# A change to a kernel

A Trainium2 kernel in Tile. Each change is traced through the code before it is run; then its result is given, and at the end why.

## The inputs

From the reference program:

~~~python
D_MODEL = 1024
BATCH = 1
SEQ = 512
DEPTH = 2
HEAD_DIM = 64
A_Q_HEADS = 8
A_KV_HEADS = 2
A_GROUP = A_Q_HEADS // A_KV_HEADS
A_WINDOW = 128
A_BLOCK = 128
B_HEADS = 8
GRID_W = 64
NA_KH = 8
NA_KW = 16
RET_HEADS = 8
RET_DK = D_MODEL // RET_HEADS
RET_DV = 2 * D_MODEL // RET_HEADS
RET_CHUNK = 128
D_FF = 4 * D_MODEL
N_EVEN = (DEPTH + 1) // 2
N_ODD = DEPTH // 2
EVEN_SPLITS = (A_Q_HEADS * HEAD_DIM, A_KV_HEADS * HEAD_DIM, A_KV_HEADS * HEAD_DIM,
               B_HEADS * HEAD_DIM, B_HEADS * HEAD_DIM, B_HEADS * HEAD_DIM)
EVEN_IN = sum(EVEN_SPLITS)
EVEN_MIX = (A_Q_HEADS + B_HEADS) * HEAD_DIM
ODD_SPLITS = (RET_HEADS * RET_DK, RET_HEADS * RET_DK, RET_HEADS * RET_DV, RET_HEADS * RET_DV)
ODD_IN = sum(ODD_SPLITS)
ODD_MIX = RET_HEADS * RET_DV
RMS_EPS = 1e-6
GN_EPS = 1e-5
kernel_name = 'hybrid_swa_natten_retention_encoder'
_drawn_inputs = setup_inputs
def setup_inputs(seed: int = 0) -> dict:
    key = jax.random.key(seed)
    ks = jax.random.split(key, 20)
    f32 = jnp.float32
    def nrm(k, shape, scale):
        return jax.random.normal(k, shape, f32) * scale
    def gain(k, shape):
        return 1.0 + 0.02 * jax.random.normal(k, shape, f32)
    hr = jnp.arange(RET_HEADS, dtype=f32)
    gamma = 1.0 - 2.0 ** (-5.0 - hr)
    base_logit = jnp.log(gamma) - jnp.log1p(-gamma)
    return {
        'x': nrm(ks[0], (BATCH, SEQ, D_MODEL), 1.0),
        'attn_norm_e': gain(ks[1], (N_EVEN, D_MODEL)),
        'w_in_e': nrm(ks[2], (N_EVEN, D_MODEL, EVEN_IN), D_MODEL ** -0.5),
        'q_norm_a': gain(ks[3], (N_EVEN, HEAD_DIM)),
        'k_norm_a': gain(ks[4], (N_EVEN, HEAD_DIM)),
        'sink_a': nrm(ks[5], (N_EVEN, A_Q_HEADS), 0.5),
        'q_norm_b': gain(ks[6], (N_EVEN, HEAD_DIM)),
        'k_norm_b': gain(ks[7], (N_EVEN, HEAD_DIM)),
        'rpb_b': nrm(ks[8], (N_EVEN, B_HEADS, 2 * NA_KH - 1, 2 * NA_KW - 1), 0.02),
        'w_out_e': nrm(ks[9], (N_EVEN, EVEN_MIX, D_MODEL), EVEN_MIX ** -0.5),
        'ret_norm_o': gain(ks[10], (N_ODD, D_MODEL)),
        'w_in_o': nrm(ks[11], (N_ODD, D_MODEL, ODD_IN), D_MODEL ** -0.5),
        'decay_fwd_o': base_logit[None] + nrm(ks[12], (N_ODD, RET_HEADS), 0.05),
        'decay_bwd_o': base_logit[None] + nrm(ks[13], (N_ODD, RET_HEADS), 0.05),
        'ret_gn_o': gain(ks[14], (N_ODD, ODD_MIX)),
        'w_out_o': nrm(ks[15], (N_ODD, ODD_MIX, D_MODEL), ODD_MIX ** -0.5),
        'mlp_norm': gain(ks[16], (DEPTH, D_MODEL)),
        'w_mlp_in': nrm(ks[17], (DEPTH, D_MODEL, D_FF), D_MODEL ** -0.5),
        'w_mlp_out': nrm(ks[18], (DEPTH, D_FF, D_MODEL), D_FF ** -0.5),
    }
def setup_inputs(seed=0):
    import zlib
    import numpy as np
    out = dict(_drawn_inputs(seed))
    spreads = {}
    factors = {'attn_norm_e': 6.672,
     'q_norm_a': 8.0,
     'k_norm_a': 8.0,
     'sink_a': 8.0,
     'q_norm_b': 8.0,
     'k_norm_b': 8.0,
     'rpb_b': 8.0,
     'ret_norm_o': 3.334,
     'ret_gn_o': 22.415,
     'mlp_norm': 7.427}
    for name, (base, spread) in spreads.items():
        noise = np.random.default_rng([zlib.crc32(name.encode()), seed]).standard_normal(out[name].shape)
        drawn = base * np.exp(spread * noise) if base else spread * noise
        out[name] = __import__('jax').numpy.asarray(drawn.astype(out[name].dtype))
    for name, factor in factors.items():
        out[name] = (out[name] * factor).astype(out[name].dtype)
    return out
~~~

## The kernel

This version passes the check below. Parts that the changes do not touch are left out, as marked.

~~~python
from contextlib import ExitStack
import numpy as np
import concourse.bass as bass
import concourse.tile as tile
from concourse import mybir
from concourse._compat import with_exitstack
F32 = mybir.dt.float32
F32R = mybir.dt.float32r
AF = mybir.ActivationFunctionType
ALU = mybir.AluOpType
PSUM = bass.MemoryType.PSUM
DRAM = bass.MemoryType.DRAM
P = 128
S = 512
D = 1024
KT = D // P
DFF = 4096
NB = S // P
HD = 64
RMS_EPS = 1e-6
GN_EPS = 1e-5
BIG = 1e30
V_ATTN, V_RET, V_MLP, V_GN, V_QA, V_KA, V_QB, V_KB = 0, 8, 16, 32, 48, 49, 50, 51
N_VEC = 52
# ... lines 25 to 43 left out
):
# ... lines 45 to 47 left out
    V = nc.vector
    G = nc.gpsimd
    consts = ctx.enter_context(tc.tile_pool(name="consts", bufs=1))
    resid = ctx.enter_context(tc.tile_pool(name="resid", bufs=1))
    wpool = ctx.enter_context(tc.tile_pool(name="wpool", bufs=2))
    stat = ctx.enter_context(tc.tile_pool(name="stat", bufs=1))
    psum = ctx.enter_context(tc.tile_pool(name="psum", bufs=1, space=PSUM))
    dram = ctx.enter_context(tc.tile_pool(name="dram", bufs=1, space=DRAM))
    def acc():
        return psum.tile([P, 512], F32, tag="acc", bufs=4, name="acc")
    def aux():
        return psum.tile([P, 512], F32, tag="aux", bufs=4, name="aux")
    ident = consts.tile([P, P], F32, name="ident")
    nc.scalar.dma_start(ident, ident_d)
    ones_r = consts.tile([P, P], F32R, name="ones_r")
    V.memset(ones_r[:].bitcast(F32), 1.0)
    gv = consts.tile([P, N_VEC], F32, name="gv")
    nc.scalar.dma_start(gv, vecs)
    hb = consts.tile([P, 24], F32, name="hb")
    nc.gpsimd.dma_start(hb, heads.partition_broadcast(P))
    idle = aux()
    for _ in range(8):
        mm(idle[:, :P], ones_r, ones_r, start=True, stop=True)
    isl = consts.tile([P, 8], F32, name="isl")
    for h in range(8):
        G.memset(isl[:, h : h + 1], 2.0 ** (h + 1))
    gq = consts.tile([P, 2], F32, name="gq")
    V.tensor_scalar(gq[:, 0:1], gv[:, V_QA : V_QA + 1], -0.125, None, op0=ALU.mult)
    V.tensor_scalar(gq[:, 1:2], gv[:, V_QB : V_QB + 1], -0.125, None, op0=ALU.mult)
    nsink = consts.tile([P, 8], F32, name="nsink")
    V.tensor_scalar(nsink, hb[:, 0:8], -1.0, None, op0=ALU.mult)
    rstd_c = consts.tile([P, 8], F32, name="rstd_c")
    consts.tile([P, 80], F32, name="filler")
    def after(ins, before):
        tc.add_manual_dep(
            ins,
            before.name,
            mybir.DependencyInfo(mybir.DependencyClass.NoSync, mybir.DependencyReason.DATA),
            reason="issue order",
        )
    def rsqrt_small(dst, v, n, pool):
        l = pool.tile([P, n], F32, tag=f"rq_l{n}", bufs=2, name="rq_l")
        act(l, v, AF.Ln)
        r0 = pool.tile([P, n], F32, tag=f"rq_r{n}", bufs=2, name="rq_r")
        act(r0, l, AF.Exp, scale=-0.5)
        t = pool.tile([P, n], F32, tag=f"rq_t{n}", bufs=2, name="rq_t")
        V.tensor_tensor(t, v, r0, op=ALU.mult)
        V.tensor_tensor(t, t, r0, op=ALU.mult)
        V.scalar_tensor_tensor(t, t, 3.0, r0, op0=ALU.subtract, op1=ALU.mult)
        V.tensor_scalar(dst, t, -0.5, None, op0=ALU.mult)
    LOAD = -1.0
    turn = [0]
    def load_w(srcs, kc, ahead=60, pieces=1, behind=None):
        raw = wpool.tile([P, 1024], F32, tag="wraw", bufs=3, name="wraw")
# ... lines 102 to 117 left out
        hi = wpool.tile([P, 1024], F32R, tag="whi", bufs=2, name="whi")
        lo = wpool.tile([P, 1024], F32R, tag="wlo", bufs=2, name="wlo")
# ... lines 120 to 137 left out
        return hv, lv
    def proj_a(w, r0, nk, c0, xs, evac):
        ps = [acc(), acc()]
        chunks = {}
        def weights(kb):
            if kb not in chunks:
                rows = slice(r0 + kb * P, r0 + min(kb + 4, nk) * P)
                chunks[kb] = load_w([w[rows, c0 : c0 + 256]], 4)
            return chunks[kb]
# ... lines 147 to 153 left out
        for m in range(2):
            evac(m, ps[m])
    def proj_b_items(srcs, ncols, xs, evac):
        ps, chunk = [], {}
        kc = 1024 // 512
        items = []
        def load(kb):
            chunk[kb] = load_w([s[kb * P : (kb + kc) * P, :] for s in srcs], kc, 20)
        def piece(kb, t):
# ... lines 163 to 179 left out
        return items
    def proj_a_items(w, r0, nk, c0, xs, evac):
        ps, chunk = [], {}
        items = []
        def load(kb):
            rows = slice(r0 + kb * P, r0 + min(kb + 4, nk) * P)
            chunk[kb] = load_w([w[rows, c0 : c0 + 256]], 4, 20)
# ... lines 187 to 203 left out
        return items
    def proj_b(srcs, ncols, xs, evac, pre=None, post=None, mid=None):
        ps = [acc() for _ in range(NB)]
        first = None
        kc = 1024 // 512
        def products(kb, k, t, hi, lo):
            xh, xl = xs[kb + k]
            lh = xh[:, t * P : (t + 1) * P]
            ll = xl[:, t * P : (t + 1) * P]
            o = ps[t][:, :ncols]
            mm(o, lh, hi[:, k, :ncols], start=kb + k == 0, stop=False)
            mm(o, lh, lo[:, k, :ncols], start=False, stop=False)
            mm(o, ll, hi[:, k, :ncols], start=False, stop=kb + k == KT - 1)
# ... lines 217 to 242 left out
    xT = [resid.tile([P, S], F32, tag=f"xT{d}", name=f"xT{d}") for d in range(KT)]
    def new_xg():
        return [
            (
                resid.tile([P, S], F32R, tag=f"xh{d}", name=f"xh{d}"),
                resid.tile([P, S], F32R, tag=f"xl{d}", name=f"xl{d}"),
            )
            for d in range(KT)
        ]
    def split_gain(dst, src, gain):
        h, l = dst
        return (
            act(h, src, AF.Copy, scale=gain),
            V.scalar_tensor_tensor(l, src, gain, h.bitcast(F32), op0=ALU.mult, op1=ALU.subtract),
        )
    class Norm:
        def __init__(self, vec):
            self.vec = vec
            self.xg = new_xg()
            self.sum = stat.tile([P, S], F32, tag="sqsum", name="sqsum")
            self.n = 0
        def add(self, d):
            split_gain(self.xg[d], xT[d], gv[:, self.vec + d : self.vec + d + 1])
            if self.n == 0:
                act(self.sum, xT[d], AF.Square)
            else:
                sq = stat.tile([P, S], F32, tag="sq", bufs=2, name="sq")
                act(sq, xT[d], AF.Square)
                (G if self.vec == V_MLP else V).tensor_tensor(self.sum, self.sum, sq, op=ALU.add)
            self.n += 1
        def rows(self):
            pb = aux()
            h = stat.tile([P, S], F32R, tag="rstd_b", name="sum_h")
            l = stat.tile([P, S], F32R, tag="sq", bufs=2, name="sum_l")
# ... lines 277 to 280 left out
            v = stat.tile([P, S], F32, tag="sq", bufs=2, name="nv")
            V.tensor_scalar(v, pb, 1.0 / D, RMS_EPS, op0=ALU.mult, op1=ALU.add)
            r = stat.tile([P, S], F32, tag="rstd_b", name="rstd_b")
            t = stat.tile([P, S], F32, tag="sq", bufs=2, name="nt")
# ... lines 285 to 291 left out
    def cols(row):
        pc = aux()
        for t in range(NB):
            nc.tensor.transpose(
                pc[:, 2 * t : 2 * t + 2], row[0:2, t * P : (t + 1) * P], ident[0:2, 0:2]
            )
        V.tensor_copy(rstd_c, pc[:, 0:8])
        return rstd_c
    def even_mixer(next_norm):
        es = ExitStack()
        pool = es.enter_context(tc.tile_pool(name="even", bufs=1))
        tiny = es.enter_context(tc.tile_pool(name="even_tiny", bufs=1))
        xg = new_xg()
        scr_v = [dram.tile([S, P], F32, name=f"scr_v{i}") for i in range(4)]
        def qk_unit(dtype=F32R):
            return pool.tile([P, 2, S], dtype, tag="qk", bufs=10, name="qk")
# ... lines 308 to 336 left out
        def keep_x(d0):
            nc.scalar.copy(xT[d0], held[d0])
            V.tensor_copy(xT[d0 + 1], held[d0 + 1])
        mixa_f = pool.tile([P, 4, S], F32, name="mixa_f")
        rstd = tiny.tile([P, NB], F32, name="rstd")
        def token_norms():
            ssq = tiny.tile([P, 4, NB], F32, name="ssq")
# ... lines 344 to 357 left out
            v = tiny.tile([P, NB], F32, name="ssv")
            V.tensor_scalar(v, ssq[:, 0], 1.0 / D, RMS_EPS, op0=ALU.mult, op1=ALU.add)
            rsqrt_small(rstd, v, NB, tiny)
        dist = pool.tile([P, 384], F32, name="dist")
        mask = pool.tile([P, 768], F32, name="mask")
        marks = []
        class HeadNorm:
            def __init__(self, raw, dsts, extra=None):
                self.raw, self.dsts, self.extra = raw, dsts, extra
                self.nh = sum(2 if lo is None else 1 for _, _, lo, _ in dsts)
                self.qn = {}
                self.ss = tiny.tile([P, NB, 6], F32, tag="ss", bufs=2, name="ss")
            def add(self, t):
                nh = self.nh
                sq = pool.tile([P, 8, HD], F32, tag="qn", bufs=3, name="qsq")
                r3 = self.raw[:, t, : nh * HD].rearrange("p (h d) -> p h d", h=nh)
                act(sq[:, :nh], r3, AF.Square)
                V.tensor_reduce(
                    self.ss[:, t, :nh], sq[:, :nh], axis=mybir.AxisListType.X, op=ALU.add
                )
            def finish(self, order):
                nh, extra = self.nh, self.extra
                self.rs = tiny.tile([P, NB, nh], F32, tag=f"rs{nh}", bufs=2, name="rs")
                v = tiny.tile([P, NB, nh], F32, tag=f"sv{nh}", bufs=2, name="sv")
# ... lines 382 to 391 left out
            def scale(self, j):
                h = sum(2 if d[2] is None else 1 for d in self.dsts[:j])
                n = 2 if self.dsts[j][2] is None else 1
                qn = pool.tile([P, 8, HD], F32, tag="qn", bufs=3, name="qn")
# ... lines 396 to 437 left out
        def raw_tile():
            return pool.tile([P, NB, 384], F32, tag="raw", bufs=1, name="raw")
        def v_split(h, l, raw, eng=V):
            nc.scalar.copy(h, raw)
            eng.tensor_tensor(l, raw, h.bitcast(F32), op=ALU.subtract)
        k_a = (qk_unit(), qk_unit())
        q_a = [qk_unit() for _ in range(4)]
        va = pool.tile([P, NB, 2, 2, HD], F32R, name="va")
        gqa, gka = gq[:, 0:1], gv[:, V_KA : V_KA + 1]
        gqb, gkb = gq[:, 1:2], gv[:, V_KB : V_KB + 1]
        def head_dsts(g, unit, nb):
            return [(g, unit, None, nb)]
        def key_dsts(g, unit, nb):
            return [(g, unit[0][:, e], unit[1][:, e], nb) for e in range(2)]
# ... lines 452 to 454 left out
        def ev_a0(t, ps):
# ... lines 456 to 467 left out
            )
        def store_v(i, raw, t):
            scr = scr_v[i][:].rearrange("(b r c) f -> r b c f", b=8, r=8)
            for r in range(2):
                nc.sync.dma_start(scr[2 * t + r], raw[r * HD : (r + 1) * HD, t, 256:384])
# ... lines 473 to 478 left out
        def ev_a1(t, ps):
            marks.append(
                act(raw_a1[:, t], ps[:, :384], AF.Copy, scale=rstd[:, t : t + 1]).ins
            )
            store_v(0, raw_a1, t)
            norm_a1.add(t)
            if t == NB - 1:
                places["a1"] = norm_a1.finish(range(2))
        def scores(ps, bias, scale, init, nm, sm, dst):
            V.tensor_tensor_reduce(
                out=dst,
                in0=ps,
                in1=bias,
                op0=ALU.add,
                op1=ALU.min,
                scale=scale,
                scalar=init,
                accum_out=nm,
            )
            act(dst, dst, AF.Exp, bias=nm, scale=-1.0, accum_out=sm)
        def small(tag):
            return tiny.tile([P, 4], F32, tag=tag, bufs=4, name=tag)
        def normalise(p, r, i):
            if i % 2:
                act(p, p, AF.Copy, scale=r)
            else:
                V.tensor_scalar(p, p, r, None, op0=ALU.mult)
        def p_tile():
            return pool.tile([P, 384], F32, tag="p", bufs=8, name="p")
        def pt_split(pt, n):
            h = pool.tile([P, 512], F32R, tag="pth", bufs=3, name="pth")
            l = pool.tile([P, 512], F32R, tag="ptl", bufs=3, name="ptl")
            nc.scalar.copy(h[:, :n], pt[:, :n])
            V.tensor_tensor(l[:, :n], pt[:, :n], h[:, :n].bitcast(F32), op=ALU.subtract)
            return h, l
        def pv_mm(o, v, ph, pl, start, stop, chain=None):
            v = v.rearrange("p a d -> p (a d)")
            a = mm(o, v, ph, start=start, stop=False, skip_group_check=True)
            b = mm(o, v, pl, start=False, stop=stop, skip_group_check=True)
            if chain is not None:
                for i in (a, b):
                    if chain:
                        after(i.ins, chain[-1])
                    chain.append(i.ins)
        def o_sum(dst, e, lo, hi):
            nc.scalar.copy(dst, lo if e == 0 else hi)
            V.tensor_tensor(dst, hi if e == 0 else lo, dst, op=ALU.add)
        class Window:
            def __init__(self, kv, n):
                self.kv, self.n = kv, n
                self.k0, self.k1 = max(n - 1, 0), min(n + 2, NB)
            def prepare(self):
                pass
            def front(self):
# ... lines 533 to 591 left out
        KEYS = (slice(0, 192), slice(64, 320), slice(192, 448), slice(320, 512))
        BIAS = ((0, 0), (1, 0), (1, 0), (2, 64))
        edges = {}
        for hl in range(2):
            for n in (0, 3):
                edges[hl, n] = pool.tile([P, 256], F32, name=f"edge{hl}{n}")
                G.memset(edges[hl, n], 0.0)
        class Pair:
            def __init__(self, i):
                self.i = i
# ... lines 602 to 604 left out
                def ev(t, ps):
                    if t == 0:
                        self.raw = raw_tile()
                        self.q, self.k = qk_unit(), (qk_unit(), qk_unit())
                        dsts = head_dsts(gqb, self.q, 4) + key_dsts(gkb, self.k, 8)
                        self.norm = HeadNorm(self.raw, dsts)
                    act(self.raw[:, t, :n], ps[:, :n], AF.Copy, scale=rstd[:, t : t + 1])
                    if i < 3:
                        store_v(i + 1, self.raw, t)
                    self.norm.add(t)
                    if t == NB - 1:
                        places[i] = self.norm.finish(range(3))
                cols = (768 + c, 1280 + c, 1920 + c)[: n // P]
                return proj_b_items([w_in_e[:, b : b + P] for b in cols], n, xg, ev)
            def load(self):
                i = self.i
                self.v = pool.tile([P, 4, 2, 2, HD], F32R, tag="v", bufs=2, name="v")
                vp = stat.tile([P, S], F32, tag="rstd_b", name="vp")
                vu = vp[:].rearrange("p (b f) -> p b f", f=P)
                scr = scr_v[i]
                nc.sync.dma_start(
                    vu[:, 0:3], scr[HD : 7 * HD, :].rearrange("(b p) f -> p b f", p=P)
                )
                nc.sync.dma_start(vu[:HD, 3], scr[7 * HD :, :])
                nc.sync.dma_start(vu[HD:, 3], scr[:HD, :])
                vv = self.v[:].rearrange("p b h a d -> p (b h) a d")
                v_split(vv[:, :, 0], vv[:, :, 1], vp[:].rearrange("p (x d) -> p x d", d=HD), G)
                self.rpb = pool.tile([P, 8, 112], F32, tag="rpbt", bufs=2, name="rpbt")
                for k in range(8):
                    src = bass.AP(
                        tensor=rpb.tensor,
                        offset=rpb.offset + k * 512 + i * 128,
                        ap=[[512, 8], [1, 16], [1, 112]],
                    )
                    with tc.issue_after(marks[-1]):
                        nc.scalar.dma_start(self.rpb[:, k], src)
                self.mixf = stat.tile([P, S], F32, tag="sq", bufs=2, name="mixf")
        class Head:
            def __init__(self, pair, hl):
                self.pair, self.hl = pair, hl
            def prepare(self):
                hl = self.hl
                if hl == 0:
                    self.pair.load()
                rv = self.pair.rpb[:, ::-1, hl * 64 : hl * 64 + 48][:, :, ::-1]
                self.bias = []
                for m0, j, b0, b1 in ((16, 0, 0, 3), (8, 1, 0, 4), (0, 2, 1, 4)):
                    nb = pool.tile([P, 256], F32, tag="nb", bufs=5, name="nb")
                    G.tensor_tensor(
                        nb[:].rearrange("p (b k c) -> p b k c", b=4, k=8)[:, b0:b1],
                        mask[:, j * 256 : (j + 1) * 256].rearrange(
                            "p (b k c) -> p b k c", b=4, k=8
                        )[:, b0:b1],
                        rv[:, :, m0 + 8 * b0 : m0 + 8 * b1].rearrange(
                            "p k (b c) -> p b k c", b=b1 - b0
                        ),
                        op=ALU.subtract,
                    )
                    self.bias.append(nb)
# ... lines 664 to 723 left out
        def ev_add(d0, final):
            def ev(m, ps):
                d = d0 + m
                V.tensor_tensor(xT[d], xT[d], ps, op=ALU.add)
                if final:
                    next_norm().add(d)
            return ev
        pairs = [Pair(i) for i in range(4)]
        mix = []
        waiting, ready = [], set(range(4))
        def split_window():
            mix.extend(new_xg())
            for k in range(4):
                v_split(mix[k][0], mix[k][1], mixa_f[:, k, :], V)
            for i in waiting:
                split_pair(i)
        def split_pair(i):
            if mix:
                v_split(mix[4 + i][0], mix[4 + i][1], pairs[i].mixf)
                ready.add(4 + i)
            else:
                waiting.append(i)
        placed = {}
        def scale_item(key, j):
            return (0.0, lambda: places[key][j][0]())
        def place_item(key, j):
            def f():
                places[key][j][1]()
                placed[key] = placed.get(key, 0) + 1
            return (0.43, f)
        def insert(items, key, n, at, step, lead):
            for j in range(n):
                items.insert(min(at - lead, len(items)), scale_item(key, j))
                at += 1
                items.insert(min(at, len(items)), place_item(key, j))
                at += step + 1
            return items
        place_at = ((7, 1, 6), (8, 1, 4), (9, 2, 5), (7, 1, 5), (9, 1, 6), (10, 2, 5))
# ... lines 762 to 778 left out
        def pump(us):
            sent[0] += us
            while fill and sent[0] > 0:
                if len(fill[0]) > 2 and fill[0][2] not in ready:
                    break
                cost, f = fill.pop(0)[:2]
                f()
                sent[0] -= max(cost, 0.0)
        def advance(it):
            return next(it, "end") != "end"
# ... lines 789 to 793 left out
        fronts, backs = [], []
        step = 0
        while step < len(units) * 6 or backs:
            i, j = step // 6, step % 6
            if j == 0 and i < len(units):
                key, n = needs[i]
                while placed.get(key, 0) < n or (i == 4 and placed.get("a1", 0) < 2):
                    sent[0] = 0.0
                    pump(0.1)
                if i == 0:
                    sent[0] = 0.0
                if i + 1 < len(units):
                    units[i + 1].prepare()
                fronts.append(units[i].front())
            rate = rates[min(i, len(units))]
            fronts = [f for f in fronts if advance(f)]
            pump(rate)
            i, j = (step - 6) // 6, (step - 6) % 6
            if j == 0 and 0 <= i < len(units):
                backs.append((i, units[i].back()))
            for b in list(backs):
                if not advance(b[1]):
                    backs.remove(b)
                    if b[0] >= 9 and b[0] % 2 == 1:
                        split_pair((b[0] - 9) // 2)
            pump(rate)
            step += 1
        sent[0] = 0.0
        pump(1e9)
        for d in range(0, KT, 2):
            proj_a(w_out_e, 6 * P, 2, d * P, mix[6:], ev_add(d, True))
        es.close()
    def store(w, hid, pool):
        rows = {}
        def turn(kb):
            t = kb // 2
            for half in range(2):
                pt = aux()
                for j in range(4):
                    nc.tensor.transpose(
                        pt[:, j * P : (j + 1) * P],
                        xT[4 * half + j][:, t * P : (t + 1) * P],
                        ident,
                    )
                r = resid.tile([P, S], F32, tag=f"xh{2 * t + half}", name="rows")
                nc.scalar.copy(r, pt)
                rows[t, half] = r
        for half in range(2):
            def ev(t, ps):
                o = pool.tile([P, S], F32, tag="s", bufs=5, name="o")
                n = 256 if (t, half) == (NB - 1, 1) else 512
                for c in range(0, 512, n):
                    V.tensor_tensor(
                        o[:, c : c + n], ps[:, c : c + n], rows[t, half][:, c : c + n], op=ALU.add
                    )
                    (nc.scalar if c else nc.sync).dma_start(
                        out[t * P : (t + 1) * P, half * 512 + c : half * 512 + c + n],
                        o[:, c : c + n],
                    )
            proj_b(
                [w[:, half * 512 : (half + 1) * 512]],
                512,
                hid,
                ev,
                post=None if half else turn,
            )
    class Seven:
        BLOCKS = ("A11", "A12", "S2", "S1", "S3", "S4", "A22")
        INPUTS = ("B11", "B21", "U2", "U1", "T3", "B22", "T4")
        def __init__(self, pool, w, norm):
            self.pool, self.w, self.norm = pool, w, norm
            self.raw, self.parts = {}, {}
            self.queue = []
            self.ins = {}
        def combine(self, i):
            pool, norm = self.pool, self.norm
            y = []
            for m in range(2):
                d = 2 * i + m
                t = pool.tile([P, S], F32, tag="s", bufs=5, name="y")
                act(t, xT[d], AF.Copy, scale=gv[:, norm.vec + d : norm.vec + d + 1])
                y.append(t)
            b11, b12 = y[0][:, :256], y[0][:, 256:]
            b21, b22 = y[1][:, :256], y[1][:, 256:]
            c = pool.tile([P, 4, 256], F32, tag="ssum", bufs=5, name="c")
            V.tensor_tensor(c[:, 0], b11, b12, op=ALU.subtract)
            V.scalar_tensor_tensor(c[:, 1], c[:, 0], -1.0, b22, op0=ALU.mult, op1=ALU.subtract)
            V.tensor_tensor(c[:, 2], b22, b12, op=ALU.subtract)
            V.scalar_tensor_tensor(c[:, 3], c[:, 1], -1.0, b21, op0=ALU.mult, op1=ALU.subtract)
            h = pool.tile([P, 4, 256], F32R, tag=f"uh{i}", name="uh")
            l = pool.tile([P, 4, 256], F32R, tag=f"ul{i}", name="ul")
            nc.scalar.copy(h, c)
            V.tensor_tensor(l, c, h[:].bitcast(F32), op=ALU.subtract)
            (xh0, xl0), (xh1, xl1) = norm.xg[2 * i], norm.xg[2 * i + 1]
            self.ins[i] = {
                "B11": (xh0[:, :256], xl0[:, :256]),
                "B21": (xh1[:, :256], xl1[:, :256]),
                "B22": (xh1[:, 256:], xl1[:, 256:]),
                "U1": (h[:, 0], l[:, 0]),
                "U2": (h[:, 1], l[:, 1]),
                "T3": (h[:, 2], l[:, 2]),
                "T4": (h[:, 3], l[:, 3]),
            }
        def source(self, u, name):
            i, j = int(name[1]) - 1, int(name[2]) - 1
            c0 = u * 512 + i * 256
            v = self.w[:, c0 : c0 + 256].rearrange("(m j p) c -> j p m c", j=2, p=P)
            return v[j]
        def load(self, u, names=("S1", "S3", "A11", "A12", "A22")):
            r = self.raw.setdefault(u, {})
            for name in names:
                tag = "ssum" if name[0] == "S" else "sraw"
                r[name] = self.pool.tile(
                    [P, 4, 256], F32, tag=tag, bufs=5 if tag == "ssum" else 3, name=tag
                )
                if name[0] == "S":
                    nc.sync.dma_start(r[name], self.source(u, "A21"))
                    second = self.source(u, "A22" if name == "S1" else "A11")
                    G.dma_start(r[name], second, accum_op=ALU.add)
                else:
                    nc.sync.dma_start(r[name], self.source(u, name))
        def split(self, u, j):
            name, r = self.BLOCKS[j], self.raw[u]
            if name == "S2":
                r[name] = self.pool.tile([P, 4, 256], F32, tag="ssum", bufs=5, name="ssum")
                V.tensor_tensor(r[name], r["S1"], r["A11"], op=ALU.add)
            if name == "S4":
                r[name] = r["S2"]
                V.tensor_tensor(r[name], r["S2"], r["A12"], op=ALU.add)
            pool, x = (wpool, "w") if j in (2, 4, 6) else (self.pool, "s")
            h, l = (
                pool.tile([P, 1024], F32R, tag=x + y, bufs=2, name=x + y)[:].rearrange(
                    "p (k c) -> p k c", k=4
                )
                for y in ("hi", "lo")
            )
            nc.scalar.copy(h, r[name])
            V.tensor_tensor(l, r[name], h.bitcast(F32), op=ALU.subtract)
            self.parts[u, j] = (h, l)
        def prepare(self, n):
            for _ in range(n):
                if self.queue:
                    self.split(*self.queue.pop(0))
        def product(self, u, j, ps, start):
            h, l = self.parts.pop((u, j))
            for m in range(2):
                o = ps[:, m * 256 : (m + 1) * 256]
                cs = slice(m * P, (m + 1) * P)
                for i in range(4):
                    bh, bl = self.ins[i][self.INPUTS[j]]
                    first = start and m == 0 and i == 0
                    mm(o, h[:, i, cs], bh, start=first, stop=False, skip_group_check=True)
                    mm(o, h[:, i, cs], bl, start=False, stop=False, skip_group_check=True)
                    mm(o, l[:, i, cs], bh, start=False, stop=i == 3, skip_group_check=True)
        def run(self, u, evac):
            pool = self.pool
            def keep(ps):
                s = pool.tile([P, S], F32, tag="s", bufs=5, name="s")
                nc.scalar.copy(s, ps)
                return s
            def add(s, ps):
                V.tensor_tensor(s, s, ps, op=ALU.add)
                return s
            def load(*names):
                if u < 7:
                    self.load(u + 1, names)
            a, b, c = acc(), aux(), acc()
            self.prepare(1)
            load("S1")
            self.product(u, 0, a, True)
            s1 = keep(a)
            self.prepare(1)
            load("S3")
            self.product(u, 1, b, True)
            evac(0, 0, add(s1, b), 1)
            self.prepare(1)
            load("A11")
            self.product(u, 2, a, False)
            s2 = keep(a)
            self.prepare(1)
            self.product(u, 3, c, True)
            s5 = keep(c)
            self.prepare(1)
            load("A12")
            self.product(u, 4, a, False)
            evac(1, 1, add(s5, keep(a)), -1)
            self.prepare(1)
            self.product(u, 5, c, False)
            evac(0, 1, add(s2, c), 1)
            self.prepare(1)
            load("A22")
            self.product(u, 6, a, False)
            evac(1, 0, a, -1)
    def mlp(layer, norm, on_final, last=False):
        with tc.tile_pool(name=f"mlp{layer}", bufs=1) as pool:
            rb = None
            seven = Seven(pool, w1[layer], norm)
            seven.queue = [(u, j) for u in range(2, 8) for j in range(7)]
            def tmp():
                return pool.tile([P, S], F32, tag="s", bufs=5, name="s")
            for q in range(4):
                blocks = [
                    [
                        pool.tile([P, 2, S], F32R, tag=f"h{x}{k}", name=f"h{x}")
# ... lines 998 to 1002 left out
                for c in range(2):
                    u = 2 * q + c
                    if u < 2:
                        for c2 in range(2):
                            def ev(m, ps):
# ... lines 1008 to 1013 left out
                                )
                                act(t, t, AF.Square)
                                nc.scalar.copy(h[:, m], t)
                                V.tensor_tensor(
                                    l[:, m], t, h[:, m].bitcast(F32), op=ALU.subtract
                                )
                            proj_a(w1[layer], 0, 8, u * 512 + c2 * 256, norm.xg, ev)
                            seven.combine(2 * u + c2)
                            if (u, c2) == (0, 1):
                                seven.load(2, ("A11", "A12"))
                            if (u, c2) == (1, 0):
                                seven.load(2, ("S1", "S3"))
                                seven.prepare(2)
                        if u == 1:
                            seven.load(2, ("A22",))
                        continue
                    def evac(fb, half, ps, sign):
                        hs = slice(half * 256, (half + 1) * 256)
                        h, l = (x[:, :, hs] for x in blocks[2 * c + fb])
                        t = ps if sign > 0 or half else tmp()
                        two = lambda v: v[:].rearrange("p (m t) -> p m t", m=2)
                        V.scalar_tensor_tensor(
                            two(t),
                            two(ps),
                            0.0,
                            rb[:, hs].unsqueeze(1).to_broadcast([P, 2, 256]),
                            op0=ALU.max if sign > 0 else ALU.min,
                            op1=ALU.mult,
                        )
                        act(t, t, AF.Square)
                        nc.scalar.copy(h, two(t))
                        V.tensor_tensor(l, two(t), h.bitcast(F32), op=ALU.subtract)
                    seven.run(u, evac)
                if q == 3 and last:
                    store(w2[layer, 3072:4096], hid, pool)
                    continue
                for d0 in range(0, KT, 2):
                    def ev2(m, ps):
                        d = d0 + m
                        V.tensor_tensor(xT[d], xT[d], ps, op=ALU.add)
                        if q == 3:
                            on_final(d)
                    proj_a(w2[layer], q * 1024, 8, d0 * P, hid, ev2)
    def odd_mixer(norm, next_norm):
        es = ExitStack()
        pool = es.enter_context(tc.tile_pool(name="odd", bufs=1))
        tiny = es.enter_context(tc.tile_pool(name="odd_tiny", bufs=1))
        dx = hb[:, 8:24]
        n = 16
        lg = tiny.tile([P, n], F32, name="lg")
        u = tiny.tile([P, n], F32, name="ls_u")
        s2 = tiny.tile([P, n], F32, name="ls_s2")
        pl = tiny.tile([P, n], F32, name="ls_p")
        V.tensor_scalar(u, dx, -1.0, None, op0=ALU.mult)
        V.tensor_tensor(u, u, dx, op=ALU.min)
        act(u, u, AF.Exp)
        V.tensor_scalar(s2, u, 2.0, None, op0=ALU.add)
        V.reciprocal(s2, s2)
        V.tensor_tensor(u, u, s2, op=ALU.mult)
        V.tensor_tensor(s2, u, u, op=ALU.mult)
        V.tensor_scalar(pl, s2, 1.0 / 17, 1.0 / 15, op0=ALU.mult, op1=ALU.add)
        for c in (13, 11, 9, 7, 5, 3, 1):
            V.tensor_tensor(pl, pl, s2, op=ALU.mult)
            V.tensor_scalar(pl, pl, 1.0 / c, None, op0=ALU.add)
        V.tensor_tensor(pl, pl, u, op=ALU.mult)
        V.tensor_scalar(u, dx, 0.0, None, op0=ALU.min)
        V.scalar_tensor_tensor(lg, pl, -2.0, u, op0=ALU.mult, op1=ALU.add)
        nlb = tiny.tile([P, 8], F32, name="nlb")
        V.tensor_scalar(nlb, lg[:, 8:16], -1.0, None, op0=ALU.mult)
        gn = tiny.tile([P, 16], F32, name="gn")
        V.tensor_scalar(gn, gv[:, V_GN : V_GN + 16], -1.0 / 512, None, op0=ALU.mult)
        gn_eps = tiny.tile([P, 1], F32, name="gn_eps")
        G.memset(gn_eps, GN_EPS)
        delta = pool.tile([P, 896], F32, name="delta")
# ... lines 1088 to 1090 left out
        def half(tag, bufs):
            return pool.tile([P, S], F32R, tag=tag, bufs=bufs, name=tag)
        def split(src, tag, bufs):
            h = half(tag + "h", bufs)
            l = half(tag + "l", bufs)
            nc.scalar.copy(h, src)
            V.tensor_tensor(l, src, h.bitcast(F32), op=ALU.subtract)
            return h, l
        def tmp(bufs=3):
            return pool.tile([P, S], F32, tag="tmp", bufs=bufs, name="tmp")
        table = {"load": [], "exp": [], "silu": []}
        def load_exp_set():
            load = nc.scalar.preload_act_table_set("natural_log_exp_and_others").ins
            for before in table["silu"]:
                after(load, before)
            table["load"], table["exp"], table["silu"] = [load], [], []
        def exp_set(b):
            for load in table["load"]:
                after(b.ins, load)
            table["exp"].append(b.ins)
        def silu_set(b):
            for before in table["exp"]:
                after(b.ins, before)
            table["silu"].append(b.ins)
        class Quarter:
            def __init__(self, qt):
                self.qt = qt
            def project(self):
                qt = self.qt
                self.q, self.k, self.v = [None] * 2, [None] * 2, [None] * NB
                def ev_q(m, ps):
                    nonlocal rb
                    rb = rb or norm.rows()
                    t = tmp()
                    V.tensor_tensor(t, ps, rb, op=ALU.mult)
                    self.q[m] = split(t, "q", 3)
                def ev_k(m, ps):
                    t = tmp()
                    V.scalar_tensor_tensor(
                        t, ps, float(np.float32(P**-0.5)), rb, op0=ALU.mult, op1=ALU.mult
                    )
                    self.k[m] = split(t, "k", 3)
                def ev_v(t, ps):
                    nonlocal rc
                    rc = rc or cols(rb)
                    r = pool.tile([P, S], F32, tag="vr", bufs=1, name="vr")
                    sm = tiny.tile([P, 2], F32, tag="vsum", bufs=2, name="vsum")
                    for h in range(2):
                        c = slice(h * 256, (h + 1) * 256)
                        act(
                            r[:, c],
                            ps[:, c],
# ... lines 1143 to 1147 left out
                    for h in range(2):
                        c = slice(h * 256, (h + 1) * 256)
                        V.tensor_scalar(r[:, c], r[:, c], sm[:, h : h + 1], None, op0=ALU.subtract)
                    self.v[t] = split(r, "v", 5)
                proj_a(w_in_o, 0, 8, qt * 256, xg, ev_q)
                if qt == 0:
# ... lines 1154 to 1157 left out
            def retain(self):
                self.o, self.r, self.sq = {}, {}, {}
                if self.qt:
                    load_exp_set()
            def head(self, hl):
                h = 2 * self.qt + hl
                strip = pool.tile([P, 896], F32, tag="strip", bufs=2, name="strip")
# ... lines 1165 to 1182 left out
                for dv in range(2):
# ... lines 1184 to 1190 left out
                    of = pool.tile([P, S], F32, tag="of", bufs=4, name="of")
                    nc.scalar.copy(of, o)
                    self.o[hl, dv] = of
                    s = pool.tile([P, S], F32, tag="gsq", bufs=3, name="gsq")
# ... lines 1195 to 1199 left out
            def stats(self, hl):
# ... lines 1201 to 1207 left out
                r = pool.tile([P, S], F32, tag="gr", bufs=2, name="gr")
# ... lines 1209 to 1215 left out
            def gate(self, cs=(0, 1)):
                if 0 in cs:
                    self.z = [None] * 4
                for c in cs:
                    def ev_g(m, ps):
# ... lines 1221 to 1224 left out
                        gt = pool.tile([P, S], F32, tag="gt", bufs=2, name="gt")
# ... lines 1226 to 1235 left out
            def output(self, a=0, b=KT):
                for d0 in range(a, b, 2):
                    def ev_o(m, ps):
                        d = d0 + m
                        V.tensor_tensor(xT[d], xT[d], ps, op=ALU.add)
                        if self.qt == 3:
                            next_norm().add(d)
                    proj_a(w_out_o, self.qt * 512, 4, d0 * P, self.z, ev_o)
# ... lines 1244 to 1262 left out
    def lazy(name, vec):
        def get():
            if name not in norms:
                norms[name] = Norm(vec)
            return norms[name]
        return get
# ... lines 1269 to 1272 left out
    mlp(1, n_mlp1(), None, last=True)
# ... lines 1274 to 1278 left out
    parts = []
# ... lines 1280 to 1289 left out
def kernel(**inputs):
# ... lines 1291 to 1295 left out
    two = lambda v: np.concatenate([v.reshape(1, HD)] * 2, axis=1)
# ... lines 1297 to 1331 left out
    arrays, args = {}, []
    for name, v in ins:
        v = np.ascontiguousarray(v)
        arrays[f"in_{name}_dram"] = v
        args.append(
            nc.dram_tensor(
# ... lines 1338 to 1340 left out
    args.append(nc.dram_tensor("out_0_dram", (S, D), F32, kind="ExternalOutput").ap())
# ... lines 1342 to 1346 left out
~~~

## The check

Each version is built for the chip and then run in the instruction-level simulator with its race detector on. The run must end, and the outputs must be finite and agree with the reference within bounds. A version can fail by a data race, a semaphore race, a deadlock, NaN or inf, wrong values, a read of memory that it has not written, or a refusal by the build. The simulator fills memory that was never written with NaN and refuses most reads of bytes that still belong to an earlier tile. Tile gives a tile its slot at its first write; tiles of one tag take their slots in the order in which the code first writes them, while other ready work may be reordered; a deadlock over slots is found when the kernel is built.

## Change 1, to the kernel above

~~~diff
--- before.py
+++ after.py
@@ -863,7 +863,7 @@
         def __init__(self, pool, w, norm):
             self.pool, self.w, self.norm = pool, w, norm
             self.raw, self.parts = {}, {}
-            self.queue = []
+            self.ready, self.last = [], []
             self.ins = {}
         def combine(self, i):
             pool, norm = self.pool, self.norm
@@ -912,14 +912,15 @@
                     G.dma_start(r[name], second, accum_op=ALU.add)
                 else:
                     nc.sync.dma_start(r[name], self.source(u, name))
-        def split(self, u, j):
-            name, r = self.BLOCKS[j], self.raw[u]
+        def total(self, u, name):
+            r = self.raw[u]
             if name == "S2":
                 r[name] = self.pool.tile([P, 4, 256], F32, tag="ssum", bufs=5, name="ssum")
                 V.tensor_tensor(r[name], r["S1"], r["A11"], op=ALU.add)
-            if name == "S4":
+            else:
                 r[name] = r["S2"]
                 V.tensor_tensor(r[name], r["S2"], r["A12"], op=ALU.add)
+        def high(self, u, j):
             pool, x = (wpool, "w") if j in (2, 4, 6) else (self.pool, "s")
             h, l = (
                 pool.tile([P, 1024], F32R, tag=x + y, bufs=2, name=x + y)[:].rearrange(
@@ -927,13 +928,11 @@
                 )
                 for y in ("hi", "lo")
             )
-            nc.scalar.copy(h, r[name])
-            V.tensor_tensor(l, r[name], h.bitcast(F32), op=ALU.subtract)
+            nc.scalar.copy(h, self.raw[u][self.BLOCKS[j]])
             self.parts[u, j] = (h, l)
-        def prepare(self, n):
-            for _ in range(n):
-                if self.queue:
-                    self.split(*self.queue.pop(0))
+        def low(self, u, j):
+            h, l = self.parts[u, j]
+            V.tensor_tensor(l, self.raw[u][self.BLOCKS[j]], h.bitcast(F32), op=ALU.subtract)
         def product(self, u, j, ps, start):
             h, l = self.parts.pop((u, j))
             for m in range(2):
@@ -945,8 +944,8 @@
                     mm(o, h[:, i, cs], bh, start=first, stop=False, skip_group_check=True)
                     mm(o, h[:, i, cs], bl, start=False, stop=False, skip_group_check=True)
                     mm(o, l[:, i, cs], bh, start=False, stop=i == 3, skip_group_check=True)
-        def run(self, u, evac):
-            pool = self.pool
+        def run(self, u, evac, more):
+            pool, ready, last = self.pool, self.ready, self.last
             def keep(ps):
                 s = pool.tile([P, S], F32, tag="s", bufs=5, name="s")
                 nc.scalar.copy(s, ps)
@@ -954,41 +953,76 @@
             def add(s, ps):
                 V.tensor_tensor(s, s, ps, op=ALU.add)
                 return s
-            def load(*names):
-                if u < 7:
-                    self.load(u + 1, names)
+            def lows():
+                while ready:
+                    ready.pop(0)()
+            def result(*args):
+                high, low = evac(*args)
+                high()
+                ready.append(low)
+            def ahead(j, low):
+                v, i = (u, j) if j < 7 else (u + 1, j - 7)
+                if v < 8:
+                    (self.low if low else self.high)(v, i)
+            def load(v, name):
+                if v < 8:
+                    self.load(v, (name,))
             a, b, c = acc(), aux(), acc()
-            self.prepare(1)
-            load("S1")
             self.product(u, 0, a, True)
+            load(u + 1, "A11")
+            ahead(2, False)
+            lows()
+            for step in last:
+                step()
+            last.clear()
+            ahead(2, True)
+            self.product(u, 1, b, True)
             s1 = keep(a)
-            self.prepare(1)
-            load("S3")
-            self.product(u, 1, b, True)
-            evac(0, 0, add(s1, b), 1)
-            self.prepare(1)
-            load("A11")
+            ahead(3, False)
+            lows()
+            self.total(u, "S4")
+            ahead(3, True)
             self.product(u, 2, a, False)
+            load(u + 1, "A12")
+            ahead(4, False)
+            t = add(s1, b)
+            result(0, 0, t, 1)
+            ahead(4, True)
+            self.product(u, 3, c, True)
             s2 = keep(a)
-            self.prepare(1)
-            self.product(u, 3, c, True)
+            ahead(5, False)
+            lows()
+            ahead(5, True)
+            self.product(u, 4, a, False)
             s5 = keep(c)
-            self.prepare(1)
-            load("A12")
-            self.product(u, 4, a, False)
-            evac(1, 1, add(s5, keep(a)), -1)
-            self.prepare(1)
+            load(u + 2, "S1")
+            load(u + 2, "S3")
+            ahead(6, False)
+            ahead(6, True)
             self.product(u, 5, c, False)
-            evac(0, 1, add(s2, c), 1)
-            self.prepare(1)
-            load("A22")
+            s3 = keep(a)
+            load(u + 1, "A22")
+            ahead(7, False)
+            t = add(s5, s3)
+            result(1, 1, t, -1)
+            ahead(7, True)
+            if u < 7:
+                self.total(u + 1, "S2")
             self.product(u, 6, a, False)
-            evac(1, 0, a, -1)
+            ahead(8, False)
+            lows()
+            t = add(s2, c)
+            result(0, 1, t, 1)
+            ahead(8, True)
+            last.append(lambda: result(1, 0, a, -1))
+            if not more:
+                lows()
+                last.pop()()
+                lows()
     def mlp(layer, norm, on_final, last=False):
         with tc.tile_pool(name=f"mlp{layer}", bufs=1) as pool:
             rb = None
             seven = Seven(pool, w1[layer], norm)
-            seven.queue = [(u, j) for u in range(2, 8) for j in range(7)]
             def tmp():
                 return pool.tile([P, S], F32, tag="s", bufs=5, name="s")
             for q in range(4):
@@ -1023,9 +1057,13 @@
                                 seven.load(2, ("A11", "A12"))
                             if (u, c2) == (1, 0):
                                 seven.load(2, ("S1", "S3"))
-                                seven.prepare(2)
+                                for j in range(2):
+                                    seven.high(2, j)
+                                    seven.low(2, j)
                         if u == 1:
                             seven.load(2, ("A22",))
+                            seven.total(2, "S2")
+                            seven.load(3, ("S1", "S3"))
                         continue
                     def evac(fb, half, ps, sign):
                         hs = slice(half * 256, (half + 1) * 256)
@@ -1040,10 +1078,16 @@
                             op0=ALU.max if sign > 0 else ALU.min,
                             op1=ALU.mult,
                         )
-                        act(t, t, AF.Square)
-                        nc.scalar.copy(h, two(t))
-                        V.tensor_tensor(l, two(t), h.bitcast(F32), op=ALU.subtract)
-                    seven.run(u, evac)
+                        def high():
+                            act(t, t, AF.Square)
+                            nc.scalar.copy(h, two(t))
+                        def low():
+                            V.tensor_tensor(l, two(t), h.bitcast(F32), op=ALU.subtract)
+                        return high, low
+                    with tc.manual_schedule(
+                        engines={mybir.EngineType.DVE, mybir.EngineType.Activation}
+                    ):
+                        seven.run(u, evac, c == 0)
                 if q == 3 and last:
                     store(w2[layer, 3072:4096], hid, pool)
                     continue
~~~

### Trace

1. The diff, hunk by hunk.
- `__init__`: `queue` becomes the lists `ready` and `last`.
- `split` becomes `total` (tag `ssum`), `high` (tags `shi`/`slo` or `whi`/`wlo`, ScalarE copy) and `low` (VectorE subtract); `prepare` goes.
- `run`: takes `more`; work is reordered around seven products over PSUM tiles `a`, `b`, `c`; loads move (`sraw`, `ssum`); the evacuation of block (1,0) is put in `last`, to run in the next call.
- `mlp`: the queue goes; the u = 0, 1 part calls `high`/`low`, `total(2, "S2")` and `load(3, ("S1", "S3"))`.
- `evac` returns `high` and `low`; `run` sits in `tc.manual_schedule` for VectorE and ScalarE, with `more` = `c == 0`.

2. Does every part exist before its product? At u = 2, parts (2,0) and (2,1) come from the loop `for j in range(2)`. Inside the run, `ahead(2..6)` come before products 2 to 6, and `ahead(7)`, `ahead(8)` make (3,0) and (3,1). `low` reads `self.parts[u, j]` while `product` pops it; each `ahead(j, True)` precedes its product. At u = 7, `v < 8` stops `ahead(7)` and `ahead(8)`. Closed.

3. Tag `ssum`, 5 slots. First writes after the four `c` tiles are S1(2), S3(2), S2(2), S1(3), S3(3): five live. In run 2, `load(u + 2, "S1")` is written after `ahead(5, True)`. By then S1(2) was read by split 3, S3(2) by split 4, and S2(2), reused as S4, by split 5. Three slots come free for S1(4), S3(4) and S2(3). Run 3 repeats this; in run 6, `v < 8` stops unit 8. No slot waits on later work.

4. Tag `sraw`, 3 slots. A11(3) is loaded after product 0 of run 2. A11(2) was read by split 0 and by `total(2, "S2")`, both earlier. A12(3) follows product 2, and A12(2) had its last read in `self.total(u, "S4")`. A22(3) follows `ahead(6, True)`, the last read of A22(2). Closed.

5. Split tags, 2 slots each. `shi` takes j = 0, 1, 3, 5. The tile of `ahead(3)` needs product 0 finished, `ahead(5)` product 1, `ahead(7)` product 3, `ahead(8)` product 5; each product is written earlier. Of the parts, `whi` takes 2, 4, 6, where 6 needs product 2 and, between the two runs of one q, the next run's 2 needs product 4. ScalarE may wait on TensorE, but on a product that precedes it, so there is no cycle.

6. Tag `s`, 5 slots, under a fixed engine order. Run order is s1, s2, s5, s3, then the `tmp()` of block (1,0), created in the next run before its s1. In the next run s1 needs the old s1, whose `low` ran before S4; s2 needs at most the old s2, whose `low` runs in the first `lows()`. No cycle follows.

7. PSUM. Product 2 accumulates into `a` after `s1 = keep(a)`; product 4 after `s2 = keep(a)`; product 6 after `s3 = keep(a)`; product 5 into `c` after `s5 = keep(c)`. Each read is traced before the next write. The deferred read of `a` lies in the next run, where `acc` needs at most two old and two new tiles: 4 slots. `b` is one of four `aux` tiles. `add(s2, c)` has one PSUM input, within the Trainium skill's limit for VectorE.

8. S4 overwrites S2 in place. `ahead(2, True)` is traced before `self.total(u, "S4")`, so both reads of S2 come first. `total(u + 1, "S2")` reads S1(u+1) and A11(u+1), both loaded earlier. Closed.

9. The deferred evacuation: which block does it write? `last.append(lambda: result(1, 0, a, -1))` keeps `a`, and through `result` the `evac` of its own run, since those belong to that call of `run`. But the body of `evac` takes `h, l = (x[:, :, hs] for x in blocks[2 * c + fb])` when it is called, and this `c` is `mlp`'s loop variable from `for c in range(2)`. It has no default argument holding it. The `c = acc()` inside `run` is another variable.

10. First trip, q = 1. u = 2 has c = 0. (0,0), (1,1) and (0,1) are called within run 2: blocks 0, 1, 0. (1,0) goes into `last`, and since `more` is true nothing flushes it. Then c becomes 1 and run 3 starts; after product 0 it executes `for step in last`. `evac(1, 0, a, -1)` now computes `blocks[2 * 1 + 1]` = `blocks[3]`, half 0, instead of `blocks[1]`, half 0.

11. Could the second call repair it? At the end of run 3, `more` is false, so `last.pop()()` calls (1,0) of u = 3 with c = 1: `blocks[3]`, half 0 again. It overwrites the misplaced data. Nobody writes `blocks[1][:, :, :256]` for q = 1. The old code called `evac(1, 0, a, -1)` inside the same run, with c = 0.

12. Who reads those bytes? `proj_a(w2[layer], q * 1024, 8, d0 * P, hid, ev2)` uses eight K tiles from `hid`. The lines that build `hid` are left out, as are those of `proj_a`; eight K tiles from four `[P, 2, S]` blocks account for all the blocks, `blocks[1]` included. Its tile in q = 1 is a new one of tag `h{x}1` in a `bufs=1` pool, whose only write is (1,1), columns 256 to 511. Columns 0 to 255 still hold the tile of q = 0, which u = 0 wrote through the `proj_a` path.

13. Middle and last trips: q = 2 (u = 4, 5) and q = 3 (u = 6, 7) lose the same half. q = 0 has no `run` call and is untouched. In the same way `high` and `low` use the `h`, `l`, `t` of their own call, so the other blocks go where they should.

14. Weighing. Slots, PSUM order and parts close in steps 2 to 8, so the traced order gives no build deadlock. The fault of step 10 is in the Python, so it holds on every schedule: the first w2 product of layer 0, q = 1 to use `blocks[1]` takes columns 0 to 255, bytes that still belong to q = 0's tile. The simulator refuses that read before any value can be compared. The forecast is a stale-tile read, with wrong values as the same fault's later face.

Verdict before the run: it reads memory that it has not written, or goes out of bounds (chance of passing: 4 in 100).

### Result

The version read memory that it had not written, or went out of bounds.

~~~text
RuntimeError: Attempt to read data for sbuf tensor hh_3627 (id: 609) accessed memory that's potentially conflicting with
  - hh_2978 (line 1031, id: 508)
~~~

## Trying a fix

Step 10 found this fault: the deferred call indexes `blocks` with the next trip's `c`. `hh_3627` (id 609) is the tile read; `hh_2978` (line 1031, id 508) is the earlier occupant, as step 12 expected. The repair fixes `c` when `evac` is defined.

~~~diff
--- before.py
+++ after.py
@@ -1066,5 +1066,5 @@
                             seven.load(3, ("S1", "S3"))
                         continue
-                    def evac(fb, half, ps, sign):
+                    def evac(fb, half, ps, sign, c=c):
                         hs = slice(half * 256, (half + 1) * 256)
                         h, l = (x[:, :, hs] for x in blocks[2 * c + fb])
~~~

The default holds 0 for the call deferred from u = 2, 4 and 6, so `blocks[1]` gets columns 0 to 255 before `proj_a` or `store` reads them. All callers pass four arguments. No tile is added: tag `s` keeps five, `acc` at most four. The remaining risk is a second fault under `tc.manual_schedule`, in later trips that the refused read kept from running; the build itself already succeeded, which weighs for a pass. Chance of passing: 90 in 100.

The patched version passed the check.

The run confirms that `c=c` cures the fault and that no second one shows in the simulator; the patched version was not run on a chip. It adds no order and gives up nothing, since the (1,0) evacuation of u = 2, 4 and 6 still runs in the next call. That `hh_2978` is the tile of step 12 stays likely, not shown. Passing the destination slices through `run` and into the stored lambda would also mend it.

## Why change 1 failed

The rule comes from Python as the code uses it: a closure reads its free variables when it is called, and an argument default is taken when the function is defined. In the passing kernel `evac` read the same `c`, but `evac(1, 0, a, -1)` was called inside its own `run`, before `c` changed. By the code, a chip would be harmed: w2 would multiply the earlier quarter's activations (not run).

The trace in hindsight. The forecast was right; steps 9 to 12 decided it, by the real cause.

Step 3 is false in "First writes after the four `c` tiles are S1(2), S3(2)": `seven.load(2, ("S1", "S3"))` follows `combine(2)`, so three `c` tiles precede them and the fourth comes after.

Step 6 is false in "the old s1, whose `low` ran before S4": `result(0, 0, t, 1)` follows `self.total(u, "S4")`, and its `low` runs in the `lows()` after `ahead(5, False)`. That is still before the next run, so no cycle follows.

Step 12 rests in part on left-out lines, `hid` and `proj_a`; the message bears out a stale read. The patched version leaves the order of slots and products as it was and passes, which settles the doubts of steps 3 to 8 for the checker.

To carry over. When a change postpones a call into a later loop trip, check every free variable that the called closure reads on being called, above all the loop variable that picks its destination buffer.
